# A change to a kernel

A Trainium2 kernel in Tile for eight cores. Each change is traced through the code before it is run; then its result is given, and at the end why.

## The inputs

From the reference program:

~~~python
D_MODEL = 2048
BATCH = 1
SEQ = 256
DEPTH = 2
RMS_EPS = 1e-5
HEAD_DIM = 64
SWA_Q_HEADS = (D_MODEL // 2) // HEAD_DIM
SWA_GQA_RATIO = 4
SWA_KV_HEADS = SWA_Q_HEADS // SWA_GQA_RATIO
SWA_GROUP = SWA_Q_HEADS // SWA_KV_HEADS
WINDOW = 128
BLOCK = 128
MLSTM_HEADS = 4
MLSTM_V_DIM = (D_MODEL // 2) // MLSTM_HEADS
MLSTM_QK_DIM = MLSTM_V_DIM // 2
MLSTM_CHUNK = 128
GATE_SOFTCAP = 15.0
FOX_HEAD_DIM = 128
FOX_HEADS = D_MODEL // FOX_HEAD_DIM
FOX_BLOCK = 128
FFN_HIDDEN = -(-(8 * D_MODEL) // (3 * 256)) * 256
EVEN_SIZES = (SWA_Q_HEADS * HEAD_DIM, SWA_KV_HEADS * HEAD_DIM, SWA_KV_HEADS * HEAD_DIM,
              MLSTM_HEADS * MLSTM_QK_DIM, MLSTM_HEADS * MLSTM_QK_DIM,
              MLSTM_HEADS * MLSTM_V_DIM, MLSTM_HEADS * MLSTM_V_DIM,
              MLSTM_HEADS, MLSTM_HEADS)
EVEN_IN = sum(EVEN_SIZES)
EVEN_MIX = SWA_Q_HEADS * HEAD_DIM + MLSTM_HEADS * MLSTM_V_DIM
FOX_IN = sum(FOX_SIZES)
FOX_MIX = FOX_HEADS * FOX_HEAD_DIM
def setup_float32(seed: int = 0) -> dict:
    key = jax.random.key(0)
    ks = jax.random.split(key, 18)
    f32 = jnp.float32
    n_even = (DEPTH + 1) // 2
    n_odd = DEPTH // 2
    nrm = lambda k, shape, s: s * jax.random.normal(k, shape, f32)
    return {
        'x': nrm(ks[0], (BATCH, SEQ, D_MODEL), 1.0),
        'norm_mix': 1.0 + nrm(ks[1], (DEPTH, D_MODEL), 0.02),
        'norm_ffn': 1.0 + nrm(ks[2], (DEPTH, D_MODEL), 0.02),
        'norm_final': 1.0 + nrm(ks[3], (D_MODEL,), 0.02),
        'w_in_even': nrm(ks[4], (n_even, D_MODEL, EVEN_IN), D_MODEL ** -0.5),
        'w_out_even': nrm(ks[5], (n_even, EVEN_MIX, D_MODEL), EVEN_MIX ** -0.5),
        'swa_sinks': nrm(ks[6], (n_even, SWA_Q_HEADS), 0.5),
        'mlstm_b_i': nrm(ks[7], (n_even, MLSTM_HEADS), 0.1),
        'mlstm_b_f': jax.random.uniform(ks[8], (n_even, MLSTM_HEADS), f32, 3.0, 6.0),
        'mlstm_head_gain': 1.0 + nrm(ks[9], (n_even, MLSTM_HEADS * MLSTM_V_DIM), 0.02),
        'w_in_odd': nrm(ks[10], (n_odd, D_MODEL, FOX_IN), D_MODEL ** -0.5),
        'fox_b_f': jax.random.uniform(ks[11], (n_odd, FOX_HEADS), f32, 1.0, 4.0),
        'w_out_odd': nrm(ks[12], (n_odd, FOX_MIX, D_MODEL), FOX_MIX ** -0.5),
        'w_gate': nrm(ks[13], (DEPTH, D_MODEL, FFN_HIDDEN), D_MODEL ** -0.5),
        'w_up': nrm(ks[14], (DEPTH, D_MODEL, FFN_HIDDEN), D_MODEL ** -0.5),
        'w_down': nrm(ks[15], (DEPTH, FFN_HIDDEN, D_MODEL), FFN_HIDDEN ** -0.5),
    }
def setup_float32(seed=0):
    import zlib
    import numpy as np
    out = dict(_drawn_inputs(seed))
    spreads = {}
    factors = {'norm_ffn': 2.854,
     'norm_final': 8.649,
     'swa_sinks': 2.866,
     'mlstm_b_i': 64.0,
     'mlstm_head_gain': 6.388}
    for name, (base, spread) in spreads.items():
        noise = np.random.default_rng([zlib.crc32(name.encode()), seed]).standard_normal(out[name].shape)
        drawn = base * np.exp(spread * noise) if base else spread * noise
        out[name] = __import__('jax').numpy.asarray(drawn.astype(out[name].dtype))
    for name, factor in factors.items():
        out[name] = (out[name] * factor).astype(out[name].dtype)
    return out
def setup_inputs():
    return {k: jnp.asarray(v).astype(jnp.bfloat16) for k, v in setup_float32(0).items()}
~~~

## The kernel

This version passes the check below.

~~~python
import numpy as np
import concourse.bass as bass
import concourse.tile as tile
from concourse import mybir
FP32 = mybir.dt.float32
BF = mybir.dt.bfloat16
ALU = mybir.AluOpType
ACTF = mybir.ActivationFunctionType
AX = mybir.AxisListType
GROUPS = [list(range(8))]
ALL = ("core_a", "core_b", "hbm")
D = 2048
P = 128
KT = 16
EPS = 1e-5
NEG = -1e30
def input_shard_spec():
    return {
        "swa_sinks": (None, ALL),
        "mlstm_head_gain": (None, ALL),
        "fox_b_f": (None, ALL),
        "w_out_odd": (None, ALL, None),
        "w_gate": (None, None, ALL),
        "w_up": (None, None, ALL),
        "w_down": (None, ALL, None),
    }
def _const_tables():
    i = np.arange(P)
    ident = np.eye(P, dtype=np.float32)
    tri_u = (i[:, None] <= i[None, :]).astype(np.float32)
    neg_tri_gt = -(i[:, None] > i[None, :]).astype(np.float32)
    q, k = i[:, None], i[None, :]
    mask_qk = np.where(k <= q, 0.0, NEG)
    mask_st = np.where(q <= k, 0.0, NEG)
    prev = np.where(k > q, -(q + P - k), NEG)
    own = np.where(k <= q, -(q - k), NEG)
    rest = np.concatenate([mask_qk, mask_st, prev, own, tri_u, neg_tri_gt], axis=1)
    row = np.zeros((8, 24), np.float32)
    om = np.zeros((8, P, 1), np.float32)
    for r in range(8):
        row[r, r // 2] = 1.0
        row[r, 8 + 4 + r // 2] = 1.0
        row[r, 16 + r % 2] = 1.0
        for j in range(2):
            row[r, 18 + j] = 2.0 ** (-8.0 * (2 * r + j + 1) / 16)
        om[r, 16 * r : 16 * r + 16] = 1.0
    return ident, rest.astype(np.float32), row, om.reshape(8 * P, 1)
class Kernel:
    def __init__(self, tc, ins, outs):
        self.tc, self.nc, self.ins, self.out = tc, tc.nc, ins, outs[0]
        self.dmas = []
    def after(self, ins, dep):
        self.tc.add_manual_dep(
            ins.ins,
            dep.ins.name,
            mybir.DependencyInfo(mybir.DependencyClass.Sync, mybir.DependencyReason.DATA),
            reason="bounded DMA queue",
        )
    def wdma(self, out, in_, gate=None, depth=3):
        ins = self.nc.sync.dma_start(out=out, in_=in_)
        if len(self.dmas) >= depth:
            self.after(ins, self.dmas[-depth])
        if gate is not None:
            self.after(ins, gate)
        self.dmas.append(ins)
        return ins
    def load_start(self):
        nc, ins, cp = self.nc, self.ins, self.cpool
        import ml_dtypes
        idn, rest, row, om = _const_tables()
        bf = lambda a: a.astype(ml_dtypes.bfloat16)
        t_id = nc.inline_tensor(bf(idn), name="ctab_ident")
        t_rest = nc.inline_tensor(bf(rest), name="ctab_rest")
        t_row = nc.inline_tensor(row, name="ctab_row")
        t_om = nc.inline_tensor(om, name="ctab_own")
        x = ins["x"]
        self.identt = cp.tile([P, P], BF, name="ident")
        self.ident = self.identt[:]
        self.xh = [self.xhp.tile([P, D], BF, name=f"xh{hf}") for hf in range(2)]
        nc.sync.dma_start(out=self.xh[0][:], in_=x[0, 0:P, :])
        nc.scalar.dma_start(out=self.ident, in_=t_id[:, :])
        w = ins["w_in_even"][0]
        self.win0 = self.winp.tile([P, KT, 904], BF, name="win", tag="win")
        wr = w.rearrange("(k p) c -> p k c", p=P)
        def ld(dst0, n, src):
            self.wdma(self.win0[:, :, dst0 : dst0 + n], wr[:, :, src], depth=4)
        self.pid = pid = nc.sync.partition_id()
        self.hid = hid = pid // 2
        ld(384, 8, slice(4608, 4616))
        nc.sync.dma_start(out=self.xh[1][:], in_=x[0, P : 2 * P, :])
        self.grow = cp.tile([32, 2, P], BF, name="grow")
        for j, nm in enumerate(("norm_mix", "norm_ffn")):
            nc.scalar.dma_start(out=self.grow[:, j, :], in_=ins[nm].rearrange("l (k p) -> (l k) p", p=P))
        self.cpc = cp.tile([P, 24], FP32, name="cpc")
        nc.sync.dma_start(out=self.cpc[:], in_=t_row[bass.ds(pid, 1), :].broadcast_to([P, 24]))
        ld(256, 128, bass.ds(hid * 128 + 1536, 128))
        self.cbf = cp.tile([P, 768], BF, name="cbf")
        nc.sync.dma_start(out=self.cbf[:], in_=t_rest[:, :])
        ld(392, 128, bass.ds(hid * 128 + 2048, 128))
        self.mask_qk = self.cbf[:, 0:128]
        self.mask_st = self.cbf[:, 128:256]
        self.dist = self.cbf[:, 256:512]
        ld(128, 64, bass.ds(hid * 64 + 1024, 64))
        ld(192, 64, bass.ds(hid * 64 + 1280, 64))
        ld(0, 128, bass.ds(pid * 128, 128))
        ld(520, 256, bass.ds(hid * 256 + 2560, 256))
        ld(776, 128, bass.ds(pid * 128 + 3584, 128))
        self.omask = cp.tile([P, 1], FP32, name="omask")
        nc.sync.dma_start(out=self.omask[:], in_=t_om[bass.ds(pid * P, P), :])
        g = nc.gpsimd
        self.wz = cp.tile([P, 512], BF, name="wz")
        g.memset(self.wz[:], 0.0)
        self.gb8 = cp.tile([P, 8], BF, name="gb8")
        g.dma_start(out=self.gb8[:, 0:4], in_=ins["mlstm_b_i"][0:1, :].broadcast_to([P, 4]))
        g.dma_start(out=self.gb8[:, 4:8], in_=ins["mlstm_b_f"][0:1, :].broadcast_to([P, 4]))
        self.sink = cp.tile([P, 2], BF, name="sink")
        g.dma_start(out=self.sink[:], in_=ins["swa_sinks"][0:1, :].broadcast_to([P, 2]))
        self.gain = cp.tile([P, 1], BF, name="gain")
        g.dma_start(out=self.gain[:], in_=ins["mlstm_head_gain"][0, :].rearrange("(p o) -> p o", o=1))
        self.foxb = cp.tile([P, 2], BF, name="foxb")
        g.dma_start(out=self.foxb[:], in_=ins["fox_b_f"][0:1, :].broadcast_to([P, 2]))
        self.gfin = cp.tile([16, D], BF, name="gfin")
        g.dma_start(out=self.gfin[:], in_=ins["norm_final"][0:D].rearrange("(o d) -> o d", o=1).broadcast_to([16, D]))
        g = nc.gpsimd
        self.va = [cp.tile([P, 257], BF, name=f"va{hf}") for hf in range(2)]
        for hf in range(2):
            g.memset(self.va[hf][:, 256:257], 1.0)
        self.mhalf = cp.tile([P, 1], FP32, name="mhalf")
        g.memset(self.mhalf[:], -0.5)
        self.qz, self.vz = [], []
        for hf in range(2):
            for lst, nm in ((self.qz, "qz"), (self.vz, "vz")):
                t = cp.tile([P, 384], BF, name=f"{nm}{hf}")
                g.memset(t[:], 0.0)
                lst.append(t)
        self.ones = cp.tile([P, P], FP32, name="ones")
        g.memset(self.ones[:], 1.0)
        self.nones = cp.tile([1, P], FP32, name="nones")
        g.memset(self.nones[:], -1.0)
        self.zrow = cp.tile([1, P], FP32, name="zrow")
        g.memset(self.zrow[:], 0.0)
        self.csh = cp.tile([P, 384], FP32, name="csh")
        self.tri_u = self.csh[:, 0:128]
        self.neg_tri_gt = self.csh[:, 128:256]
        self.i15 = self.csh[:, 256:384]
        self.gainf = cp.tile([P, 1], FP32, name="gainf")
        self.diag = cp.tile([P, P], BF, name="diag")
        self.wout, self.gu, self.dn = [None] * 2, [[], []], [[], []]
    def load_wo(self, l, gate=None):
        self.wout[l] = t = self.wop.tile([P, 2, D], BF, name=f"wo{l}", tag="wo")
        for j in range(2):
            if l == 0:
                src = self.ins["w_out_even"][0][bass.ds(self.pid * P + 1024 * j, P), :]
            else:
                src = self.ins["w_out_odd"][0][j * P : (j + 1) * P, :]
            self.wdma(t[:, j, :], src, gate)
    def load_gu(self, l, js, gate=None):
        g = self.ins["w_gate"][l].rearrange("(k p) c -> p k c", p=P)
        u = self.ins["w_up"][l].rearrange("(k p) c -> p k c", p=P)
        for j in js:
            t = self.gup.tile([P, 2, 1408], BF, name=f"gu{l}_{j}", tag="gu")
            self.wdma(t[:, :, 0:704], g[:, 2 * j : 2 * j + 2, :], gate)
            self.wdma(t[:, :, 704:1408], u[:, 2 * j : 2 * j + 2, :], gate)
            self.gu[l].append(t)
    def load_dn(self, l, js=range(6), gate=None):
        d = self.ins["w_down"][l]
        for j in js:
            n = min(P, 704 - j * P)
            t = self.dnp.tile([n, D], BF, name=f"dn{l}_{j}", tag="dn")
            self.wdma(t[:], d[j * P : j * P + n, :], gate)
            self.dn[l].append(t)
    def load_in1(self, gate=None):
        w = self.ins["w_in_odd"][0].rearrange("(k p) c -> p k c", p=P)
        self.win1 = self.winp.tile([P, KT, 770], BF, name="win", tag="win")
        pid = self.pid
        self.wdma(self.win1[:, :, 768:770], w[:, :, bass.ds(pid * 2 + 3 * D, 2)], gate)
        for j in (2, 0, 1):
            for kh in range(2):
                ks = slice(8 * kh, 8 * kh + 8)
                self.wdma(self.win1[:, ks, 256 * j : 256 * j + 256], w[:, ks, bass.ds(pid * 256 + j * D, 256)], gate)
    def mm(self):
        return self.pmm.tile([P, 512], FP32, name="mm", tag="mm")
    at = mm
    def trb(self):
        return self.ptr.tile([P, 1024], BF, name="trb", tag="trb")
    def casts(self):
        g = self.nc.gpsimd
        g.tensor_copy(self.csh[:, 0:256], self.cbf[:, 512:768])
        g.tensor_scalar(self.csh[:, 256:384], self.ident, 15.0, None, op0=ALU.mult)
        g.tensor_copy(self.gainf[:], self.gain[:])
    def gcols(self):
        nc = self.nc
        self.gcol = self.cpool.tile([P, 4, KT], FP32, name="gcol")
        ps = self.trb()
        for j in range(2):
            nc.tensor.transpose(ps[:, 32 * j : 32 * j + 32], self.grow[:, j, :], self.ident[0:32, 0:32])
        nc.vector.tensor_copy(
            self.gcol[:].rearrange("p (l j) k -> p j l k", l=2), ps[:, 0:64].rearrange("p (j l k) -> p j l k", j=2, l=2)
        )
    def warm(self, n):
        ps = self.mm()
        for _ in range(n):
            self.nc.tensor.matmul(ps[:], self.wz[:, 0:P], self.wz[:], start=True, stop=True)
    def norm_t(self, gi, hf):
        nc, xh = self.nc, self.xh[hf]
        xt = self.xtp.tile([P, KT, P], BF, name="xt", tag="xt")
        self.first = None
        for half in range(2):
            ps = self.trb()
            for k in range(8):
                kt = half * 8 + k
                t = nc.tensor.transpose(ps[:, k * P : (k + 1) * P], xh[:, kt * P : (kt + 1) * P], self.ident)
                self.first = self.first or t
            for q in range(2):
                k0 = half * 8 + q * 4
                gb = self.gcol[:, gi, k0 : k0 + 4].unsqueeze(2).broadcast_to([P, 4, P])
                nc.vector.tensor_tensor(
                    xt[:, k0 : k0 + 4, :], ps[:, q * 512 : q * 512 + 512].rearrange("p (k t) -> p k t", k=4), gb, op=ALU.mult
                )
        junk = self.jkp.tile([P, D], BF, name="junk", tag="junk")
        st = self.smp.tile([P, 6], FP32, name="st", tag=f"st{hf}")
        nc.scalar.activation(junk[:], xh[:], ACTF.Square, accum_out=st[:, 0:1])
        nc.vector.tensor_scalar(st[:, 1:2], st[:, 0:1], 1.0 / D, EPS, op0=ALU.mult, op1=ALU.add)
        nc.gpsimd.tensor_tensor(st[:, 2:3], st[:, 1:2], self.mhalf[:], op=ALU.pow)
        nc.vector.tensor_scalar(st[:, 3:4], st[:, 2:3], 0.5, None, op0=ALU.mult)
        nc.vector.tensor_tensor(st[:, 4:5], st[:, 2:3], st[:, 3:4], op=ALU.mult)
        return xt, st
    def proj(self, xt, w, c0, n, ps=None, o=0):
        ps = self.mm() if ps is None else ps
        for kt in range(KT):
            self.nc.tensor.matmul(ps[:, o : o + n], xt[:, kt, :], w[:, kt, c0 : c0 + n], start=(kt == 0), stop=(kt == KT - 1))
        return ps
    def swa(self, hf, nt, mix):
        nc, wk, sm = self.nc, self.wkp, self.smp
        xt, st = nt
        rstd = st[:, 2:3]
        ps = self.proj(xt, self.win0, 0, 256)
        qz, vz = self.qz[hf], self.vz[hf]
        head = lambda t: t[:].rearrange("p (a c) -> p a c", a=2)[:, :, 0:64]
        two = lambda a: a.unsqueeze(1).broadcast_to([P, 2, 64])
        kk = wk.tile([P, 128], BF, name="skk", tag=f"skk{hf}")
        nc.vector.tensor_scalar(
            head(qz), ps[:, 0:128].rearrange("p (a d) -> p a d", a=2), rstd, 0.125, op0=ALU.mult, op1=ALU.mult
        )
        nc.vector.tensor_scalar(kk[:].rearrange("p (a d) -> p a d", a=2), two(ps[:, 128:192]), rstd, None, op0=ALU.mult)
        nc.scalar.activation(head(vz), two(ps[:, 192:256]), ACTF.Copy, scale=rstd)
        yield
        pt = self.trb()
        for j, src in enumerate((qz[:, 0:128], qz[:, 128:256], kk[:])):
            nc.tensor.transpose(pt[:, j * P : (j + 1) * P], src, self.ident)
        qkt = wk.tile([P, 3, P], BF, name="sqkt", tag=f"sqkt{hf}")
        nc.scalar.copy(qkt[:], pt[:, 0:384].rearrange("p (a t) -> p a t", a=3))
        self.sk[hf] = qkt
        yield
        nb = hf + 1
        sc = self.at()
        for h in range(2):
            for b in range(nb):
                o = h * 256 + (b + 2 - nb) * P
                nc.tensor.matmul(sc[:, o : o + P], qkt[:, h, :], self.sk[b][:, 2, :], start=True, stop=True)
        lo = 0 if hf else P
        s = wk.tile([P, 2, 256], FP32, name="sc", tag=f"sc{hf}")
        for h in range(2):
            nc.vector.scalar_tensor_tensor(
                s[:, h, lo:256], self.dist[:, lo:256], self.cpc[:, 18 + h : 19 + h], sc[:, h * 256 + lo : h * 256 + 256],
                op0=ALU.mult, op1=ALU.add,
            )
        m = sm.tile([P, 12], FP32, name="sm", tag=f"sm{hf}")
        nc.vector.tensor_reduce(m[:, 0:2], s[:, :, lo:256], axis=AX.X, op=ALU.max)
        nc.vector.tensor_tensor(m[:, 2:4], m[:, 0:2], self.sink[:], op=ALU.max)
        nc.vector.tensor_scalar(m[:, 4:6], m[:, 2:4], -1.0, None, op0=ALU.mult)
        nc.vector.tensor_tensor(m[:, 6:8], self.sink[:], m[:, 2:4], op=ALU.subtract)
        p = wk.tile([P, 2, 256], BF, name="sp", tag=f"sp{hf}")
        for h in range(2):
            nc.scalar.activation(p[:, h, lo:256], s[:, h, lo:256], ACTF.Exp, bias=m[:, 4 + h : 5 + h], accum_out=m[:, 8 + h : 9 + h])
        nc.scalar.activation(m[:, 6:8], m[:, 6:8], ACTF.Exp)
        nc.vector.tensor_tensor(m[:, 10:12], m[:, 8:10], m[:, 6:8], op=ALU.add)
        nc.vector.reciprocal(m[:, 10:12], m[:, 10:12])
        for h in range(2):
            nc.vector.tensor_scalar(p[:, h, lo:256], p[:, h, lo:256], m[:, 10 + h : 11 + h], None, op0=ALU.mult)
        yield
        pt = self.trb()
        for h in range(2):
            for b in range(nb):
                o = (b + 2 - nb) * P
                nc.tensor.transpose(pt[:, h * 256 + b * P : h * 256 + b * P + P], p[:, h, o : o + P], self.ident)
        ptT = wk.tile([P, 2, 256], BF, name="spT", tag=f"spT{hf}")
        nc.vector.tensor_copy(ptT[:, :, 0 : nb * P], pt[:, 0:512].rearrange("p (a k) -> p a k", a=2)[:, :, 0 : nb * P])
        yield
        po = self.at()
        for h in range(2):
            for b in range(nb):
                nc.tensor.matmul(
                    po[:, 0:P], self.vz[b][:, h * P : h * P + P], ptT[:, h, b * P : b * P + P],
                    start=(h == 0 and b == 0), stop=(h == 1 and b == nb - 1),
                )
        nc.scalar.copy(mix[:, 0, :], po[:, 0:P])
        yield
    def gates(self):
        nc = self.nc
        g = self.gt
        nc.scalar.activation(g[:, 0:4], g[:, 4:8], ACTF.Tanh, scale=1.0 / 15.0)
        tf = g[:, 0:4].rearrange("p (h a) -> p h a", a=2)[:, :, 1:2]
        e = g[:, 8:10].unsqueeze(2)
        nc.scalar.activation(e, tf, ACTF.Exp, scale=-15.0)
        nc.scalar.activation(g[:, 10:12], g[:, 8:10], ACTF.Ln, bias=1.0)
    def mlstm(self, hf, nt, mix):
        nc, wk, sm = self.nc, self.wkp, self.smp
        xt, st = nt
        rstd = st[:, 2:3]
        ps = self.proj(xt, self.win0, 256, 136)
        g = sm.tile([P, 40], FP32, name="gates", tag=f"gates{hf}")
        G = lambda a, b=None: g[:, a : (b or a + 1)]
        nc.vector.scalar_tensor_tensor(G(0, 8), ps[:, 128:136], rstd, self.gb8[:], op0=ALU.mult, op1=ALU.add)
        oh = self.cpc[:, 0:16].rearrange("p (a k) -> p a k", a=2)
        nc.vector.tensor_tensor(
            G(8, 24).rearrange("p (a k) -> p a k", a=2), g[:, 0:8].unsqueeze(1).broadcast_to([P, 2, 8]), oh, op=ALU.mult
        )
        nc.vector.tensor_reduce(
            self.gt[:, 4 + 2 * hf : 6 + 2 * hf], G(8, 24).rearrange("p (a k) -> p a k", a=2), axis=AX.X, op=ALU.add
        )
        zi, sp = self.gt[:, 2 * hf : 2 * hf + 1], self.gt[:, 10 + hf : 11 + hf]
        qm = wk.tile([P, P], FP32, name="qm", tag=f"qm{hf}")
        qb = wk.tile([P, 3, P], BF, name="qb", tag=f"qb{hf}")
        nc.vector.tensor_scalar(qm[:], ps[:, 0:128], rstd, float(P) ** -0.5, op0=ALU.mult, op1=ALU.mult)
        nc.vector.tensor_copy(qb[:, 0, :], qm[:])
        yield
        self.proj(xt, self.win0, 392, 128, ps, 256)
        nc.vector.tensor_scalar(qb[:, 1, :], ps[:, 256:384], rstd, None, op0=ALU.mult)
        yield
        pg = self.at()
        nc.tensor.matmul(pg[:, 0:1], self.tri_u, sp, start=True, stop=True)
        nc.tensor.matmul(pg[0:1, 128:256], zi, self.i15, start=True, stop=False)
        nc.tensor.matmul(pg[0:1, 128:256], sp, self.tri_u, start=False, stop=True)
        nc.tensor.matmul(pg[0:1, 4:5], sp, self.ones[:, 0:1], start=True, stop=True)
        mr = sm.tile([1, 130], FP32, name="mrow", tag=f"mrow{hf}")
        init = self.mprev[0:1, 0:1] if hf else 0.0
        nc.vector.tensor_tensor_scan(mr[0:1, 0:128], pg[0:1, 128:256], self.zrow[:], init, op0=ALU.max, op1=ALU.add)
        nc.vector.tensor_copy(G(30), pg[:, 0:1])
        nc.vector.scalar_tensor_tensor(G(31), zi, 15.0, G(30), op0=ALU.mult, op1=ALU.add)
        if hf == 0:
            self.mprev = sm.tile([1, 2], FP32, name="mprev", tag="mprev")
            nc.vector.tensor_tensor(self.mprev[0:1, 0:1], mr[0:1, 127:128], pg[0:1, 4:5], op=ALU.subtract)
        yield
        pm = self.at()
        nc.tensor.matmul(pm[:, 0:1], mr[0:1, 0:128], self.ones[0:1, 0:1], start=True, stop=True)
        nc.tensor.matmul(pm[:, 128:256], self.nones[:], mr[0:1, 0:128], start=True, stop=False)
        nc.tensor.matmul(pm[:, 128:256], self.ident, self.mask_st, start=False, stop=True)
        src = mr[0:1, 127:128] if hf == 0 else self.mprev[0:1, 0:1]
        nc.tensor.matmul(pm[:, 2:3], self.ones[0:1, :], src, start=True, stop=True)
        dt = wk.tile([P, P], FP32, name="dt", tag=f"dt{hf}")
        nc.vector.tensor_copy(G(32), pm[:, 0:1])
        nc.vector.tensor_tensor(G(33), G(30), G(32), op=ALU.subtract)
        if hf == 0:
            nc.scalar.activation(G(34), pm[:, 2:3], ACTF.Exp, scale=-1.0, bias=G(31))
            nc.scalar.activation(dt[:], pm[:, 128:256], ACTF.Exp, bias=G(31))
            kw = wk.tile([P, P], BF, name="kw", tag="kw")
            nc.vector.tensor_scalar(kw[:], qb[:, 1, :], G(34), None, op0=ALU.mult)
        else:
            nc.vector.tensor_tensor(G(34), pm[:, 2:3], G(32), op=ALU.subtract)
            nc.scalar.activation(G(34), G(34), ACTF.Exp)
            nc.scalar.activation(dt[:], pm[:, 128:256], ACTF.Exp, bias=G(31))
            nc.vector.tensor_scalar(qb[:, 2, :], qm[:], G(34), None, op0=ALU.mult)
        nc.scalar.activation(G(33), G(33), ACTF.Exp)
        yield
        nq = 2 + hf
        pt = self.trb()
        for j in range(nq):
            nc.tensor.transpose(pt[:, j * P : (j + 1) * P], qb[:, j, :], self.ident)
        qt = wk.tile([P, 3, P], BF, name="qt", tag=f"qt{hf}")
        nc.scalar.copy(qt[:, 0:nq, :], pt[:, 0 : nq * P].rearrange("p (a t) -> p a t", a=nq))
        yield
        pv = self.proj(xt, self.win0, 520, 256)
        va = self.va[hf]
        nc.scalar.activation(va[:, 0:256], pv[:, 0:256], ACTF.Copy, scale=rstd)
        yield
        pk = self.at()
        nc.tensor.matmul(pk[:, 0:P], qt[:, 1, :], qt[:, 0, :], start=True, stop=True)
        pp = wk.tile([P, P], BF, name="pp", tag=f"pp{hf}")
        nc.vector.tensor_tensor(pp[:], pk[:, 0:P], dt[:], op=ALU.mult)
        yield
        pn = self.at()
        nc.tensor.matmul(pn[:, 0:257], pp[:], va[:], start=True, stop=(hf == 0))
        if hf:
            nc.tensor.matmul(pn[:, 0:257], qt[:, 2, :], self.cst[:], start=False, stop=True)
        else:
            pc = self.at()
            nc.tensor.matmul(pc[:, 0:257], kw[:], va[:], start=True, stop=True)
            self.cst = wk.tile([P, 257], BF, name="cst", tag="cst")
            nc.vector.tensor_copy(self.cst[:], pc[:, 0:257])
        junk = self.jkp.tile([P, 256], BF, name="junk2", tag="junk2")
        nc.scalar.activation(junk[:], pn[:, 0:256], ACTF.Square, accum_out=G(36))
        nc.vector.tensor_copy(G(35), pn[:, 256:257])
        nc.vector.scalar_tensor_tensor(G(35), G(35), -1.0, G(35), op0=ALU.mult, op1=ALU.max)
        nc.vector.tensor_tensor(G(35), G(35), G(33), op=ALU.max)
        nc.vector.scalar_tensor_tensor(G(35), G(35), 4.0 * EPS, G(35), op0=ALU.mult, op1=ALU.mult)
        t1 = wk.tile([P, P], FP32, name="t1", tag=f"t1{hf}")
        nc.vector.tensor_scalar(t1[:], pn[:, 0:128], self.cpc[:, 16:17], None, op0=ALU.mult)
        nc.vector.scalar_tensor_tensor(t1[:], pn[:, 128:256], self.cpc[:, 17:18], t1[:], op0=ALU.mult, op1=ALU.add)
        nc.vector.scalar_tensor_tensor(G(37), G(36), 4.0 / 256, G(35), op0=ALU.mult, op1=ALU.add)
        nc.gpsimd.tensor_tensor(G(37), G(37), self.mhalf[:], op=ALU.pow)
        yield
        po = self.proj(xt, self.win0, 776, 128)
        th = wk.tile([P, P], FP32, name="th", tag=f"th{hf}")
        nc.scalar.activation(th[:], po[:, 0:P], ACTF.Tanh, scale=st[:, 3:4])
        nc.vector.scalar_tensor_tensor(t1[:], th[:], 1.0, t1[:], op0=ALU.add, op1=ALU.mult)
        mem = wk.tile([P, P], BF, name="mem", tag=f"mem{hf}")
        nc.vector.tensor_scalar(mem[:], t1[:], G(37), None, op0=ALU.mult)
        yield
        pt = self.trb()
        nc.tensor.transpose(pt[:, 0:P], mem[:], self.ident)
        nc.scalar.activation(mix[:, 1, :], pt[:, 0:P], ACTF.Copy, scale=self.gainf[:])
        yield
    def fox(self, hf, nt, mix):
        nc, wk, sm = self.nc, self.wkp, self.smp
        xt, st = nt
        rstd = st[:, 2:3]
        pv = self.proj(xt, self.win1, 512, 258)
        g = sm.tile([P, 16], FP32, name="fg", tag=f"fg{hf}")
        nc.vector.scalar_tensor_tensor(g[:, 0:2], pv[:, 256:258], rstd, self.foxb[:], op0=ALU.mult, op1=ALU.add)
        nc.vector.scalar_tensor_tensor(g[:, 2:4], g[:, 0:2], -1.0, g[:, 0:2], op0=ALU.mult, op1=ALU.max)
        nc.vector.tensor_scalar(g[:, 4:6], g[:, 0:2], 0.0, None, op0=ALU.min)
        nc.scalar.activation(g[:, 6:8], g[:, 2:4], ACTF.Exp, scale=-1.0)
        nc.scalar.activation(g[:, 8:10], g[:, 6:8], ACTF.Ln, bias=1.0)
        v = wk.tile([P, 256], BF, name="fv", tag=f"fv{hf}")
        nc.scalar.activation(v[:], pv[:, 0:256], ACTF.Copy, scale=rstd)
        nc.vector.tensor_tensor(g[:, 10:12], g[:, 8:10], g[:, 4:6], op=ALU.subtract)
        spb = wk.tile([P, 2, P], FP32, name="spb", tag=f"spb{hf}")
        for h in range(2):
            nc.gpsimd.tensor_scalar(spb[:, h, :], self.ones[:], g[:, 10 + h : 11 + h], None, op0=ALU.mult)
        yield
        pq = self.proj(xt, self.win1, 0, 512)
        qk = wk.tile([P, 512], BF, name="fqk", tag=f"sc{hf}")
        nc.vector.tensor_scalar(qk[:, 0:256], pq[:, 0:256], rstd, float(P) ** -0.5, op0=ALU.mult, op1=ALU.mult)
        nc.scalar.activation(qk[:, 256:512], pq[:, 256:512], ACTF.Copy, scale=rstd)
        yield
        pt = self.trb()
        for j in range(4):
            nc.tensor.transpose(pt[:, j * P : (j + 1) * P], qk[:, j * P : (j + 1) * P], self.ident)
        qkt = wk.tile([P, 4, P], BF, name="fqkt", tag=f"fqkt{hf}")
        nc.vector.tensor_copy(qkt[:], pt[:, 0:512].rearrange("p (a t) -> p a t", a=4))
        self.fk[hf], self.fv[hf], self.fs[hf] = qkt, v, spb
        yield
        nb = hf + 1
        sc = self.at()
        for h in range(2):
            for b in range(nb):
                o = slice(h * 256 + b * P, h * 256 + b * P + P)
                own = b == hf
                nc.tensor.matmul(
                    sc[:, o], self.fs[b][:, h, :], self.tri_u if own else self.neg_tri_gt, start=True, stop=False
                )
                if own:
                    nc.tensor.matmul(sc[:, o], self.ident, self.mask_qk, start=False, stop=False)
                nc.tensor.matmul(sc[:, o], qkt[:, h, :], self.fk[b][:, 2 + h, :], start=False, stop=True)
        s3 = sc[:].rearrange("p (a k) -> p a k", a=2)[:, :, 0 : nb * P]
        m = sm.tile([P, 6], FP32, name="fm", tag=f"fm{hf}")
        nc.vector.tensor_reduce(m[:, 0:2], s3, axis=AX.X, op=ALU.max, negate=True)
        p = wk.tile([P, 2, 256], BF, name="fp", tag=f"sp{hf}")
        for h in range(2):
            nc.scalar.activation(
                p[:, h, 0 : nb * P], sc[:, h * 256 : h * 256 + nb * P], ACTF.Exp, bias=m[:, h : h + 1], accum_out=m[:, 2 + h : 3 + h]
            )
        nc.vector.reciprocal(m[:, 4:6], m[:, 2:4])
        for h in range(2):
            nc.vector.tensor_scalar(p[:, h, 0 : nb * P], p[:, h, 0 : nb * P], m[:, 4 + h : 5 + h], None, op0=ALU.mult)
        yield
        pt = self.trb()
        for h in range(2):
            for b in range(nb):
                o = h * 256 + b * P
                nc.tensor.transpose(pt[:, o : o + P], p[:, h, b * P : b * P + P], self.ident)
        ptT = wk.tile([P, 2, 256], BF, name="fpT", tag=f"spT{hf}")
        nc.vector.tensor_copy(ptT[:, :, 0 : nb * P], pt[:, 0:512].rearrange("p (a k) -> p a k", a=2)[:, :, 0 : nb * P])
        yield
        po = self.at()
        for h in range(2):
            for b in range(nb):
                nc.tensor.matmul(
                    po[:, h * P : h * P + P], self.fv[b][:, h * P : h * P + P], ptT[:, h, b * P : b * P + P],
                    start=(b == 0), stop=(b == nb - 1),
                )
        nc.scalar.copy(mix[:], po[:, 0:256].rearrange("p (a t) -> p a t", a=2))
        yield
    def new_part(self, hf):
        return self.ptp.tile([P, D], BF, name="part", tag=f"part{hf}")
    def evac(self, part, c, ps, hf, act=False):
        cs = slice(c * 512, c * 512 + 512)
        if act:
            self.nc.scalar.copy(part[:, cs], ps[:])
        else:
            self.nc.vector.scalar_tensor_tensor(
                part[:, cs], self.xh[hf][:, cs], self.omask[:], ps[:], op0=ALU.mult, op1=ALU.add
            )
    def outproj(self, l, mix, hf):
        nc, w = self.nc, self.wout[l]
        part = self.new_part(hf)
        for c in range(4):
            ps = self.mm()
            cs = slice(c * 512, c * 512 + 512)
            act = c % 2 == 0
            if act:
                nc.tensor.matmul(ps[:], self.diag[:], self.xh[hf][:, cs], start=True, stop=False)
            for k in range(2):
                nc.tensor.matmul(ps[:], mix[:, k, :], w[:, k, cs], start=(k == 0 and not act), stop=(k == 1))
            self.evac(part, c, ps, hf, act)
        return part
    def ffn(self, l, nt, hf, cut=7):
        nc, wk = self.nc, self.wkp
        xt, st = nt
        hm = wk.tile([P, 704], BF, name="hm", tag=f"hm{hf}")
        ht = wk.tile([P, 6, P], BF, name="ht", tag=f"ht{hf}")
        pt = None
        for c0, n in ((0, 512), (512, 192)):
            pg, pu = self.mm(), self.mm()
            for kt in range(KT):
                w = self.gu[l][kt // 2]
                for ps, o in ((pg, 0), (pu, 704)):
                    nc.tensor.matmul(
                        ps[:, 0:n], xt[:, kt, :], w[:, kt % 2, o + c0 : o + c0 + n], start=(kt == 0), stop=(kt == KT - 1)
                    )
                if c0 == 0 and kt == cut:
                    yield
                if c0 and kt == 11:
                    pt = self.trb()
                    for j in range(4):
                        nc.tensor.transpose(pt[:, j * P : (j + 1) * P], hm[:, j * P : (j + 1) * P], self.ident)
                    nc.vector.tensor_copy(ht[:, 0:4, :], pt[:, 0:512].rearrange("p (a t) -> p a t", a=4))
            th = wk.tile([P, 512], BF, name="gth", tag="gth")
            nc.scalar.activation(th[:, 0:n], pg[:, 0:n], ACTF.Tanh, scale=st[:, 3:4])
            t2 = wk.tile([P, 512], FP32, name="gt2", tag="gt2")
            nc.vector.scalar_tensor_tensor(t2[:, 0:n], th[:, 0:n], 1.0, pg[:, 0:n], op0=ALU.add, op1=ALU.mult)
            nc.vector.scalar_tensor_tensor(
                hm[:, c0 : c0 + n], pu[:, 0:n], st[:, 4:5], t2[:, 0:n], op0=ALU.mult, op1=ALU.mult
            )
            yield
        part = self.new_part(hf)
        self.parts[hf] = part
        dn = self.dn[l]
        lhs = [ht[:, j, :] for j in range(5)] + [ht[0:64, 5, :]]
        pss = [None] * 4
        def down(c, ks):
            if pss[c] is None:
                pss[c] = self.mm()
            for k in ks:
                nc.tensor.matmul(pss[c][:], lhs[k], dn[k][:, c * 512 : c * 512 + 512], start=(k == 0), stop=(k == 5))
        down(0, range(4))
        down(1, range(4))
        pt = self.trb()
        nc.tensor.transpose(pt[:, 0:P], hm[:, 512:640], self.ident)
        nc.tensor.transpose(pt[0:64, P : 2 * P], hm[:, 640:704], self.ident)
        nc.scalar.copy(ht[:, 4, :], pt[:, 0:P])
        nc.vector.tensor_copy(ht[0:64, 5, :], pt[0:64, P : 2 * P])
        yield
        down(2, range(4))
        for c in range(2):
            down(c, (4, 5))
            self.evac(part, c, pss[c], hf)
        down(2, (4, 5))
        self.evac(part, 2, pss[2], hf)
        yield
        down(3, range(6))
        self.evac(part, 3, pss[3], hf)
        yield
    def reduce(self, part, hf):
        tc = self.tc
        red = self.rdp.tile([16, D], BF, name="red", tag=f"red{hf}")
        with tc.collective(replica_groups=GROUPS, shared_outs=[red[:]], shared_ins=[part[:]], sems=1, stream=f"s{hf}") as cc:
            (r,) = cc.sems
            inc = cc.remote_dma_broadcast_einops(red[:], part[:], remote_sem=r, reduce="R (S t) c -> S t c", op=ALU.add)
            cc.wait_inc(r, inc, acquire=[red[:]], acquire_for_writing=[part[:]])
        return red
    def gather(self, src, hf):
        tc = self.tc
        dst = self.xhp.tile([P, D], BF, name=f"xh{hf}")
        with tc.collective(replica_groups=GROUPS, shared_outs=[dst[:]], sems=1, stream=f"s{hf}") as cc:
            (r,) = cc.sems
            inc = cc.remote_dma_broadcast_einops(dst[:], src[:], remote_sem=r, repeat="R t c -> S (R t) c")
            cc.wait_inc(r, inc, acquire=[dst[:]])
        return dst
    def exchange_steps(self, part, hf):
        tc = self.tc
        red = self.rdp.tile([16, D], BF, name="red", tag=f"red{hf}")
        dst = self.xhp.tile([P, D], BF, name=f"xh{hf}")
        with tc.collective(
            replica_groups=GROUPS, shared_outs=[red[:], dst[:]], shared_ins=[part[:]], sems=2, stream=f"s{hf}"
        ) as cc:
            r, g = cc.sems
            inc = cc.remote_dma_broadcast_einops(red[:], part[:], remote_sem=r, reduce="R (S t) c -> S t c", op=ALU.add)
            cc.wait_inc(r, inc, acquire=[red[:]], acquire_for_writing=[part[:]])
            yield
            inc = cc.remote_dma_broadcast_einops(dst[:], red[:], remote_sem=g, repeat="R t c -> S (R t) c")
            self.gathered = cc.triggers[-1]
            cc.wait_inc(g, inc, acquire=[dst[:]])
        self.xh[hf] = dst
    def exchange(self, part, hf):
        for _ in self.exchange_steps(part, hf):
            pass
    def finish(self, part, hf):
        tc, nc = self.tc, self.nc
        h = self.rdp.tile([16, D], BF, name="red", tag=f"red{hf}")
        full = self.xhp.tile([P, D], BF, name=f"xh{hf}")
        st = self.smp.tile([16, 3], FP32, name="fst", tag=f"fst{hf}")
        y = self.rdp.tile([16, D], BF, name="y", tag="y")
        with tc.collective(
            replica_groups=GROUPS, shared_outs=[h[:], full[:]], shared_ins=[part[:]], sems=2, stream=f"s{hf}"
        ) as cc:
            r, g = cc.sems
            inc = cc.remote_dma_broadcast_einops(h[:], part[:], remote_sem=r, reduce="R (S t) c -> S t c", op=ALU.add)
            cc.wait_inc(r, inc, acquire=[h[:]], acquire_for_writing=[part[:]])
            junk = self.jkp.tile([P, D], BF, name="junk", tag="junk")
            nc.scalar.activation(junk[0:16, :], h[:], ACTF.Square, accum_out=st[:, 0:1])
            hg = self.rdp.tile([16, D], BF, name="hg", tag="hg")
            nc.vector.tensor_tensor(hg[:], h[:], self.gfin[:], op=ALU.mult)
            nc.vector.tensor_scalar(st[:, 1:2], st[:, 0:1], 1.0 / D, EPS, op0=ALU.mult, op1=ALU.add)
            nc.gpsimd.tensor_tensor(st[:, 2:3], st[:, 1:2], self.mhalf[0:16, :], op=ALU.pow)
            nc.vector.tensor_scalar(y[:, 0:1536], hg[:, 0:1536], st[:, 2:3], None, op0=ALU.mult)
            nc.scalar.activation(y[:, 1536:D], hg[:, 1536:D], ACTF.Copy, scale=st[:, 2:3])
            inc = cc.remote_dma_broadcast_einops(full[:], y[:], remote_sem=g, repeat="R t c -> S (R t) c")
            cc.wait_inc(g, inc, acquire=[full[:]])
        nc.sync.dma_start(out=self.out[0, hf * P : (hf + 1) * P, :], in_=full[:])
    def run(self):
        tc, nc = self.tc, self.nc
        sb = lambda n, b: tc.sbuf_pool(name=n, bufs=b)
        with (
            sb("cst", 1) as self.cpool, sb("xh", 1) as self.xhp, sb("win", 1) as self.winp,
            sb("wo", 2) as self.wop, sb("gu", 8) as self.gup, sb("dn", 6) as self.dnp,
            sb("xt", 2) as self.xtp, sb("jk", 1) as self.jkp, sb("sm", 1) as self.smp,
            sb("wk", 1) as self.wkp, sb("pt", 1) as self.ptp, sb("rd", 1) as self.rdp,
            tc.psum_pool(name="pmm", bufs=6) as self.pmm,
            tc.psum_pool(name="ptr", bufs=2) as self.ptr,
        ):
            self.sk = [None] * 2
            self.parts = [None] * 2
            self.fk, self.fv, self.fs = [None] * 2, [None] * 2, [None] * 2
            with tc.manual_schedule(engines={mybir.EngineType.PE, mybir.EngineType.Pool, mybir.EngineType.Activation}):
                self.body()
    def body(self):
        nc, wk = self.nc, self.wkp
        mixes = lambda: [wk.tile([P, 2, P], BF, name="mix", tag=f"mix{hf}") for hf in range(2)]
        self.load_start()
        self.load_wo(0)
        self.load_gu(0, range(0, 5))
        self.gt = self.smp.tile([P, 12], FP32, name="gt", tag="gt")
        nt = [None, None]
        mix = mixes()
        self.warm(9)
        self.gcols()
        nt[0] = self.norm_t(0, 0)
        self.warm(4)
        nt[1] = self.norm_t(0, 1)
        self.warm(6)
        self.casts()
        A = self.mlstm(0, nt[0], mix[0])
        next(A)
        B = self.mlstm(1, nt[1], mix[1])
        next(B)
        self.gates()
        a, b = [self.swa(hf, nt[hf], mix[hf]) for hf in range(2)]
        for s in (A, B, A, B, a, A, a, A, A, a, A, B, A, A, b, a, A, b, a):
            next(s)
            if s is b:
                self.warm(2)
        nc.gpsimd.tensor_scalar(self.diag[:], self.ident, self.omask[:], None, op0=ALU.mult)
        self.exchange(self.outproj(0, mix[0], 0), 0)
        self.load_gu(0, range(5, 8), gate=self.gathered)
        self.load_dn(0, range(0, 2))
        for s in (B, b, B, B, b, B, B, b):
            next(s)
        nt[0] = self.norm_t(1, 0)
        f = self.ffn(0, nt[0], 0, 2)
        next(f)
        next(B)
        for s in (A, B, a, b):
            assert next(s, 1) == 1
        self.exchange(self.outproj(0, mix[1], 1), 1)
        self.load_dn(0, range(2, 6), gate=self.gathered)
        self.load_in1()
        for _ in f:
            pass
        nt[1] = self.norm_t(1, 1)
        self.exchange(self.parts[0], 0)
        self.load_wo(1, gate=self.gathered)
        f = self.ffn(0, nt[1], 1)
        next(f), next(f), next(f)
        nt[0] = self.norm_t(2, 0)
        self.load_gu(1, range(0, 4))
        mix = mixes()
        A = self.fox(0, nt[0], mix[0])
        next(A), next(A)
        next(f), next(A), next(f), next(A), next(f)
        self.exchange(self.parts[1], 1)
        self.load_gu(1, range(4, 8), gate=self.gathered)
        next(A), next(A)
        assert next(A, 1) == 1
        xa = self.exchange_steps(self.outproj(1, mix[0], 0), 0)
        next(xa)
        self.warm(16)
        nt[1] = self.norm_t(2, 1)
        assert next(xa, 1) == 1
        self.load_dn(1)
        B = self.fox(1, nt[1], mix[1])
        next(B), next(B)
        nt[0] = self.norm_t(3, 0)
        next(B), next(B)
        f = self.ffn(1, nt[0], 0)
        next(f)
        next(B), next(B)
        assert next(B, 1) == 1
        self.exchange(self.outproj(1, mix[1], 1), 1)
        for _ in f:
            pass
        nt[1] = self.norm_t(3, 1)
        self.finish(self.parts[0], 0)
        for _ in self.ffn(1, nt[1], 1):
            pass
        self.finish(self.parts[1], 1)
def kernel(tc, ins, outs):
    Kernel(tc, ins, outs).run()
~~~

## The check

Each version is built for the chip and then run in the instruction-level simulator with its race detector on. The run must end, and the outputs must be finite and agree with the reference within bounds. A version can fail by a data race, a semaphore race, a deadlock, NaN or inf, wrong values, a read of memory that it has not written, or a refusal by the build. The simulator fills memory that was never written with NaN and refuses most reads of bytes that still belong to an earlier tile. Tile gives a tile its slot at its first write; tiles of one tag take their slots in the order in which the code first writes them, while other ready work may be reordered; a deadlock over slots is found when the kernel is built.

## Change 1, to the kernel above

~~~diff
--- before.py
+++ after.py
@@ -34,7 +34,8 @@
     mask_st = np.where(q <= k, 0.0, NEG)
     prev = np.where(k > q, -(q + P - k), NEG)
     own = np.where(k <= q, -(q - k), NEG)
-    rest = np.concatenate([mask_qk, mask_st, prev, own, tri_u, neg_tri_gt], axis=1)
+    blk = (i[:, None] // 8 == i[None, :] // 8).astype(np.float32)
+    rest = np.concatenate([mask_qk, mask_st, prev, own, tri_u, neg_tri_gt, blk], axis=1)
     row = np.zeros((8, 24), np.float32)
     om = np.zeros((8, P, 1), np.float32)
     for r in range(8):
@@ -94,7 +95,7 @@
         self.cpc = cp.tile([P, 24], FP32, name="cpc")
         nc.sync.dma_start(out=self.cpc[:], in_=t_row[bass.ds(pid, 1), :].broadcast_to([P, 24]))
         ld(256, 128, bass.ds(hid * 128 + 1536, 128))
-        self.cbf = cp.tile([P, 768], BF, name="cbf")
+        self.cbf = cp.tile([P, 896], BF, name="cbf")
         nc.sync.dma_start(out=self.cbf[:], in_=t_rest[:, :])
         ld(392, 128, bass.ds(hid * 128 + 2048, 128))
         self.mask_qk = self.cbf[:, 0:128]
@@ -119,8 +120,9 @@
         g.dma_start(out=self.gain[:], in_=ins["mlstm_head_gain"][0, :].rearrange("(p o) -> p o", o=1))
         self.foxb = cp.tile([P, 2], BF, name="foxb")
         g.dma_start(out=self.foxb[:], in_=ins["fox_b_f"][0:1, :].broadcast_to([P, 2]))
-        self.gfin = cp.tile([16, D], BF, name="gfin")
-        g.dma_start(out=self.gfin[:], in_=ins["norm_final"][0:D].rearrange("(o d) -> o d", o=1).broadcast_to([16, D]))
+        self.gfin = cp.tile([P, 256], BF, name="gfin")
+        gf = ins["norm_final"][0:D].rearrange("(c f) -> c f", c=8)
+        g.dma_start(out=self.gfin[:].rearrange("(t c) f -> t c f", c=8), in_=gf.unsqueeze(0).broadcast_to([16, 8, 256]))
         g = nc.gpsimd
         self.va = [cp.tile([P, 257], BF, name=f"va{hf}") for hf in range(2)]
         for hf in range(2):
@@ -139,10 +141,11 @@
         g.memset(self.nones[:], -1.0)
         self.zrow = cp.tile([1, P], FP32, name="zrow")
         g.memset(self.zrow[:], 0.0)
-        self.csh = cp.tile([P, 384], FP32, name="csh")
+        self.csh = cp.tile([P, 512], FP32, name="csh")
         self.tri_u = self.csh[:, 0:128]
         self.neg_tri_gt = self.csh[:, 128:256]
-        self.i15 = self.csh[:, 256:384]
+        self.i15 = self.csh[:, 384:512]
+        self.blk = self.csh[:, 256:384]
         self.gainf = cp.tile([P, 1], FP32, name="gainf")
         self.diag = cp.tile([P, P], BF, name="diag")
         self.wout, self.gu, self.dn = [None] * 2, [[], []], [[], []]
@@ -185,8 +188,8 @@
         return self.ptr.tile([P, 1024], BF, name="trb", tag="trb")
     def casts(self):
         g = self.nc.gpsimd
-        g.tensor_copy(self.csh[:, 0:256], self.cbf[:, 512:768])
-        g.tensor_scalar(self.csh[:, 256:384], self.ident, 15.0, None, op0=ALU.mult)
+        g.tensor_copy(self.csh[:, 0:384], self.cbf[:, 512:896])
+        g.tensor_scalar(self.csh[:, 384:512], self.ident, 15.0, None, op0=ALU.mult)
         g.tensor_copy(self.gainf[:], self.gain[:])
     def gcols(self):
         nc = self.nc
@@ -427,7 +430,7 @@
         nc.vector.tensor_tensor(g[:, 10:12], g[:, 8:10], g[:, 4:6], op=ALU.subtract)
         spb = wk.tile([P, 2, P], FP32, name="spb", tag=f"spb{hf}")
         for h in range(2):
-            nc.gpsimd.tensor_scalar(spb[:, h, :], self.ones[:], g[:, 10 + h : 11 + h], None, op0=ALU.mult)
+            nc.vector.tensor_scalar(spb[:, h, :], self.ones[:], g[:, 10 + h : 11 + h], None, op0=ALU.mult)
         yield
         pq = self.proj(xt, self.win1, 0, 512)
         qk = wk.tile([P, 512], BF, name="fqk", tag=f"sc{hf}")
@@ -598,25 +601,30 @@
             pass
     def finish(self, part, hf):
         tc, nc = self.tc, self.nc
-        h = self.rdp.tile([16, D], BF, name="red", tag=f"red{hf}")
+        h = self.rdp.tile([P, 256], BF, name="hfin", tag=f"hfin{hf}")
         full = self.xhp.tile([P, D], BF, name=f"xh{hf}")
-        st = self.smp.tile([16, 3], FP32, name="fst", tag=f"fst{hf}")
-        y = self.rdp.tile([16, D], BF, name="y", tag="y")
+        st = self.smp.tile([P, 3], FP32, name="fst", tag=f"fst{hf}")
+        y = self.rdp.tile([P, 256], BF, name="y", tag=f"y{hf}")
+        rows = lambda t: t[:].rearrange_multi_partition("(t c) f -> t c f", c=8)
+        cols = lambda t: t[:].rearrange("p (c f) -> p c f", c=8)
         with tc.collective(
             replica_groups=GROUPS, shared_outs=[h[:], full[:]], shared_ins=[part[:]], sems=2, stream=f"s{hf}"
         ) as cc:
             r, g = cc.sems
-            inc = cc.remote_dma_broadcast_einops(h[:], part[:], remote_sem=r, reduce="R (S t) c -> S t c", op=ALU.add)
+            inc = cc.remote_dma_broadcast_einops(
+                rows(h), cols(part), remote_sem=r, reduce="R (S t) c f -> S t c f", op=ALU.add
+            )
             cc.wait_inc(r, inc, acquire=[h[:]], acquire_for_writing=[part[:]])
-            junk = self.jkp.tile([P, D], BF, name="junk", tag="junk")
-            nc.scalar.activation(junk[0:16, :], h[:], ACTF.Square, accum_out=st[:, 0:1])
-            hg = self.rdp.tile([16, D], BF, name="hg", tag="hg")
-            nc.vector.tensor_tensor(hg[:], h[:], self.gfin[:], op=ALU.mult)
-            nc.vector.tensor_scalar(st[:, 1:2], st[:, 0:1], 1.0 / D, EPS, op0=ALU.mult, op1=ALU.add)
-            nc.gpsimd.tensor_tensor(st[:, 2:3], st[:, 1:2], self.mhalf[0:16, :], op=ALU.pow)
-            nc.vector.tensor_scalar(y[:, 0:1536], hg[:, 0:1536], st[:, 2:3], None, op0=ALU.mult)
-            nc.scalar.activation(y[:, 1536:D], hg[:, 1536:D], ACTF.Copy, scale=st[:, 2:3])
-            inc = cc.remote_dma_broadcast_einops(full[:], y[:], remote_sem=g, repeat="R t c -> S (R t) c")
+            junk = self.jkp.tile([P, 256], BF, name="junk2", tag="junk2")
+            nc.scalar.activation(junk[:], h[:], ACTF.Square, accum_out=st[:, 0:1])
+            ps = self.mm()
+            nc.tensor.matmul(ps[:, 0:1], self.blk, st[:, 0:1], start=True, stop=True)
+            nc.vector.tensor_scalar(st[:, 1:2], ps[:, 0:1], 1.0 / D, EPS, op0=ALU.mult, op1=ALU.add)
+            nc.gpsimd.tensor_tensor(st[:, 2:3], st[:, 1:2], self.mhalf[:], op=ALU.pow)
+            nc.vector.scalar_tensor_tensor(y[:], h[:], st[:, 2:3], self.gfin[:], op0=ALU.mult, op1=ALU.mult)
+            inc = cc.remote_dma_broadcast_einops(
+                cols(full), rows(y), remote_sem=g, repeat="R t c f -> S (R t) c f"
+            )
             cc.wait_inc(g, inc, acquire=[full[:]])
         nc.sync.dma_start(out=self.out[0, hf * P : (hf + 1) * P, :], in_=full[:])
     def run(self):
@@ -664,7 +672,7 @@
         nc.gpsimd.tensor_scalar(self.diag[:], self.ident, self.omask[:], None, op0=ALU.mult)
         self.exchange(self.outproj(0, mix[0], 0), 0)
         self.load_gu(0, range(5, 8), gate=self.gathered)
-        self.load_dn(0, range(0, 2))
+        self.load_dn(0)
         for s in (B, b, B, B, b, B, B, b):
             next(s)
         nt[0] = self.norm_t(1, 0)
@@ -674,35 +682,31 @@
         for s in (A, B, a, b):
             assert next(s, 1) == 1
         self.exchange(self.outproj(0, mix[1], 1), 1)
-        self.load_dn(0, range(2, 6), gate=self.gathered)
         self.load_in1()
         for _ in f:
             pass
         nt[1] = self.norm_t(1, 1)
         self.exchange(self.parts[0], 0)
         self.load_wo(1, gate=self.gathered)
-        f = self.ffn(0, nt[1], 1)
-        next(f), next(f), next(f)
+        for _ in self.ffn(0, nt[1], 1):
+            pass
+        self.load_gu(1, range(0, 2))
         nt[0] = self.norm_t(2, 0)
-        self.load_gu(1, range(0, 4))
+        self.exchange(self.parts[1], 1)
+        self.load_gu(1, range(2, 6), gate=self.gathered)
         mix = mixes()
         A = self.fox(0, nt[0], mix[0])
-        next(A), next(A)
-        next(f), next(A), next(f), next(A), next(f)
-        self.exchange(self.parts[1], 1)
-        self.load_gu(1, range(4, 8), gate=self.gathered)
-        next(A), next(A)
+        for _ in range(4):
+            next(A)
+        nt[1] = self.norm_t(2, 1)
+        B = self.fox(1, nt[1], mix[1])
+        next(B), next(A), next(A)
         assert next(A, 1) == 1
-        xa = self.exchange_steps(self.outproj(1, mix[0], 0), 0)
-        next(xa)
-        self.warm(16)
-        nt[1] = self.norm_t(2, 1)
-        assert next(xa, 1) == 1
+        self.exchange(self.outproj(1, mix[0], 0), 0)
+        self.load_gu(1, range(6, 8), gate=self.gathered)
         self.load_dn(1)
-        B = self.fox(1, nt[1], mix[1])
-        next(B), next(B)
+        next(B), next(B), next(B)
         nt[0] = self.norm_t(3, 0)
-        next(B), next(B)
         f = self.ffn(1, nt[0], 0)
         next(f)
         next(B), next(B)
~~~

### Trace

1. The diff, in order.
   - `_const_tables`: `blk` becomes the seventh 128-column block of `rest`.
   - `cbf` grows from 768 to 896 columns.
   - `gfin` goes from `[16, D]` to `[P, 256]`, loaded through a view that splits the partitions.
   - `csh` grows from 384 to 512 columns; `i15` moves to 384:512 and `blk` sits at 256:384; `casts` follows.
   - `spb` in `fox` moves from gpsimd to vector.
   - `finish` uses `[P, 256]` tiles `hfin{hf}` and `y{hf}`, tag `junk2`, a PSUM tile of tag `mm`, and four-axis einops.
   - `body`: `load_dn(0)` is loaded whole; ffn(0, 1) runs in one go; the `gu` loads are regrouped 2, 4, 2; fox A and B are re-interleaved; `exchange_steps` and `warm(16)` go.

2. Do the constants land where they are read? `rest` has blocks 0 to 6, so `blk` is columns 768:896. The copy `self.csh[:, 0:384], self.cbf[:, 512:896]` puts tri_u at 0:128, neg_tri_gt at 128:256 and blk at 256:384. The multiply by 15 writes 384:512, which `i15` names. Blocks of 8 ones are exact in bfloat16. The copy runs in `casts`, before the first mlstm step. Closed.

3. Space: `gfin` drops 3584 bytes per partition, `hg` disappears with 4096, and the old `y` of 4096 becomes two of 512. Additions are 256 for `cbf`, 512 for `csh` and 1024 for two `hfin`. The total shrinks.

4. Who fills `gfin`? The line is `g.dma_start(out=self.gfin[:].rearrange("(t c) f -> t c f", c=8), in_=gf.unsqueeze(0).broadcast_to([16, 8, 256]))`. With a row of 256 elements, the destination steps are [8 rows, 16], [1 row, 8], [1, 256]. Can its first two dims be merged into one of 128 partitions? The source has step 0 over t and step 256 over c, so the printed operands need the separate c dim. The second destination dim therefore steps whole partitions. The Trainium skill's DMA page warns that the DGE takes the partition from dim 0 only and applies later steps inside that partition's row. Trip t=0, c=0 names partition 0 correctly; t=0, c=1 would land 512 bytes further on in partition 0, outside `gfin`; t=15, c=7 would land 3584 bytes past the row start in partition 120. Partitions such as 1 and 127 would get nothing from this load.

5. Does a line make that view special? In `finish` the same split is written `t[:].rearrange_multi_partition("(t c) f -> t c f", c=8)`, a distinct call for exactly a view that splits partitions. The `gfin` line uses plain `rearrange`. Nothing printed gives this plain DMA a shape register or another permitted route. So the operand breaks the addressing rule for an SBUF-side pattern, either refused when traced or carried to wrong bytes. Which of these the builder does is not in the printed lines. The suspicion stands.

6. Are the `finish` shapes right otherwise? `cols(part)` is [128, 8, 256]; "R (S t) c f -> S t c f" gives 16 tokens of 8 pieces, matching `rows(h)`, so partition 8t+c holds columns 256c to 256c+255. The Square's accumulator gives each partition's partial sum. `blk` as stationary operand adds the 8 partitions of one token, both operands fp32, into one PSUM column. The vector op reads one PSUM input. `pow` on gpsimd reads only SBUF. The gather's repeat restores [128, 8, 256] in `full`. Sound, provided `gfin` is filled.

7. `spb` on vector: all operands are SBUF, `g[:, 10:12]` is written by vector just above, and Tile places the wait. The PE reads come two steps later. Legal.

8. `load_dn(0)`: six tiles take six first-use slots, so no release is needed. The next `dn` tiles wait for both layer-0 ffn passes, which are finished in PE order before `load_dn(1)`. No cycle.

9. `gu`: layer 0 fills eight slots. `load_gu(1, range(0, 2))` is traced after all of ffn(0, 1), so its slots free without later work. Tiles 2 to 5 are gated on the gather trigger of `parts[1]`; tiles 6 and 7 on that of the outproj exchange, which needs `wo1`, loaded earlier. Order by index stays 0..7 for `self.gu[1]`.

10. Generator counts: fox has six yields. A gets 4, then 2, then the ending assert. B gets 1, 3, 2, then its assert. B's score step reads `fk[0]` and `fs[0]`, set by A's third step. Counts agree.

11. `xt` has two slots. norm_t(2, 0) reuses norm_t(1, 0)'s, read by the finished ffn(0, 0); norm_t(2, 1) reuses norm_t(1, 1)'s, read by the finished ffn(0, 1); norm_t(3, 0) reuses A's, whose projections ended at step 2. Each `part` tag is rewritten after its exchange with `acquire_for_writing`. On Pool, the pow of norm_t(2, 1) comes after the hf 1 exchange it needs and before the next hf 0 exchange. No wait points backwards.

12. Weighing: the reorder and the `finish` arithmetic close. The one open place is the `gfin` destination of step 4, in `load_start`, met while the kernel is traced and on every schedule. A refusal of the partition-splitting view is the likeliest first failure; if it were let through, unfilled or foreign bytes would be met in `finish`. The forecast is a build refusal, with real doubt because the view names the intended elements if addressing is read flat.

Verdict before the run: the build refuses it (chance of passing: 36 in 100).

### Result

The version read memory that it had not written, or went out of bounds.

~~~text
concourse.bass_interp.WorkerFailure: Worker process crashed during simulation: 1 (exit code 1), 2 (exit code 1), 3 (exit code 1), 4 (exit code 1), 5 (exit code 1), 6 (exit code 1), 7 (exit code 1), 8 (exit code 1)
Worker 1 raised ValueError: gfin_175: access pattern [[2048, 16], [1, 2048]] at element offset 0, with 2-byte elements, spans bytes [0, 4096) of each partition, counted from the tensor's first byte there, but the tensor's bytes there are [0, 512). On trn2 a run past the end does not wrap into the next partition: it lands on whatever is allocated after the tensor in the same one. Keep the access inside the tensor, or allocate one tensor that covers the whole range
(The other workers' errors are in this exception's `raised`, and on stderr.)
~~~

## Trying a fix

Step 4 found this. The message's `gfin_175` pattern [[2048, 16], [1, 2048]] is its two later dims merged: 4096 bytes against 512. The repair must name each partition in dim 0. `rows` and `cols` in `finish` are not this plain form.

~~~diff
--- before.py
+++ after.py
@@ -123,5 +123,6 @@
         self.gfin = cp.tile([P, 256], BF, name="gfin")
         gf = ins["norm_final"][0:D].rearrange("(c f) -> c f", c=8)
-        g.dma_start(out=self.gfin[:].rearrange("(t c) f -> t c f", c=8), in_=gf.unsqueeze(0).broadcast_to([16, 8, 256]))
+        for t in range(16):
+            g.dma_start(out=self.gfin[8 * t : 8 * t + 8, :], in_=gf)
         g = nc.gpsimd
         self.va = [cp.tile([P, 257], BF, name=f"va{hf}") for hf in range(2)]
~~~

Each of the 16 loads writes 8 whole partitions of 256 elements, so its last byte is inside the 512 bytes of `gfin`, and t from 0 to 15 fills all 128 partitions with column piece c on partition 8t+c. Space is unchanged. The new risk is 15 more DMAs on the Pool queue, all needed only in `finish`. A second fault may have been hidden in the four-axis exchanges or the reordered body, which the first run never reached. Chance of passing: 77 in 100.

The patched version passed the check.

The run confirms that the sixteen loads fill `gfin` and that the exchanges and the reordered body pass with it; it was not made on a chip. The patch cures the fault. It gives up the single DMA: Pool now issues sixteen. "`rows` and `cols` in `finish` are not this plain form" is half right: `cols` is a plain `rearrange`, but splits no partitions.

## Why change 1 failed

Deciding rule, from the skill's SBUF and DMA pages: an operand's partitions come from dim 0 alone, and later steps stay in that partition. Before the change `gfin` was `[16, D]`, whose rows were whole partitions. A chip would go wrong too: the DMA page says such a pattern builds, runs and puts data in unrelated SBUF bytes (measured on trn2). Here 3584 bytes past `gfin` would be overwritten in 16 partitions.

The trace in hindsight. Steps 4 and 5 reached the line and the addressing. Step 12 chose wrongly between the two ways it could fail: "A refusal of the partition-splitting view is the likeliest first failure". It assumed a build check on this view. The DMA page, cited in step 4, says of such a pattern that it "Builds and runs but mis-addresses", and that a run past the tensor's end does too. That pointed to an access out of bounds in the run. Step 12's other branch, "unfilled or foreign bytes would be met in `finish`", is false too: the pattern in the message is that of the load's destination, so the simulator stopped at the load itself.

Step 4's "so the printed operands need the separate c dim" is false: c and f are contiguous in the source as well as in the destination, and the message shows the destination's merged. Step 7's "The PE reads come two steps later" miscounts, without effect on the result: `spb` is written in the first step of `fox` and first read in its fourth.

Step 12 also kept "real doubt because the view names the intended elements if addressing is read flat", which the rule quoted in step 4 excludes. Its "the reorder and the `finish` arithmetic close" agrees with the run of the patched version.

To carry over. When a change spreads a row over partitions, write out the [step, count] list of each SBUF-side DMA operand with contiguous dims merged: where a plain `rearrange` or a hand-built pattern puts a partition step after dim 0 and its later dims merge into one run, and are contiguous on the other side of the DMA as well, as here, that run goes past the tile's row (the DMA page exempts only a destination walked through a DGE shape register), and by that page it builds, so expect an out-of-bounds access before a refusal.
